# A change to a kernel

A Trainium2 kernel in raw Bass. Each change is traced through the code before it is run; then its result is given, and at the end why.

## The inputs

From the reference program:

~~~python
D_MODEL = 1024
BATCH = 1
SEQ = 256
DEPTH = 2
HEAD_DIM = 64
HEADS_A = 8
HEADS_B = 8
HEADS_C = 8
WIDTH = HEADS_A * HEAD_DIM
N_BRANCH = 3
ROPE_DIM = HEAD_DIM // 4
ROPE_THETA = 500000.0
MOBA_BLOCK = 256
MOBA_TOPK = 3
MOBA_Q_CHUNK = 32
IDX_HEADS = 8
IDX_DIM = 64
DSA_TOPK_MAX = 256
Q_BLOCK = 128
RMS_EPS = 1e-6
SECTION_SIZES = (
    WIDTH, WIDTH, WIDTH, WIDTH,
    WIDTH, WIDTH, WIDTH, WIDTH,
    WIDTH, WIDTH, WIDTH, WIDTH,
    IDX_HEADS * IDX_DIM, IDX_DIM, IDX_HEADS,
    HEADS_C,
    N_BRANCH * D_MODEL,
)
D_IN = sum(SECTION_SIZES)
SPLIT_POINTS = tuple(int(v) for v in np.cumsum(SECTION_SIZES)[:-1])
GRID_W = 64
CTX_LEN = 256
N_FOURIER_GROUPS = 4
FOURIER_GROUP_DIM = D_MODEL // 8
FOURIER_WIDTH = N_FOURIER_GROUPS * FOURIER_GROUP_DIM
N_SGU_HEADS = 4
SGU_HEAD_DIM = D_MODEL // 8
SGU_WIDTH = N_SGU_HEADS * SGU_HEAD_DIM
CHUNK = 128
EVEN_IN_WIDTH = FOURIER_WIDTH + 2 * SGU_WIDTH
EVEN_OUT_WIDTH = FOURIER_WIDTH + SGU_WIDTH
NA_HEADS = 16
def setup_inputs(seed=0):
    out = dict(first_inputs(seed))
    for name, value in second_inputs(seed + 1).items():
        if name != "x":
            out[name + "_2"] = value
    return out
def setup_inputs(seed=0):
    import zlib
    import numpy as np
    out = dict(_drawn_inputs(seed))
    spreads = {}
    factors = {'norm_gain': 3.842,
     'even_b_s_2': 3.418,
     'odd_q_g_2': 8.0,
     'odd_k_g_2': 8.0,
     'odd_rpb_2': 38.052,
     'ffn_conv_b_2': 8.0}
    for name, (base, spread) in spreads.items():
        noise = np.random.default_rng([zlib.crc32(name.encode()), seed]).standard_normal(out[name].shape)
        drawn = base * np.exp(spread * noise) if base else spread * noise
        out[name] = __import__('jax').numpy.asarray(drawn.astype(out[name].dtype))
    for name, factor in factors.items():
        out[name] = (out[name] * factor).astype(out[name].dtype)
    return out
~~~

## The kernel

This version passes the check below. Parts that the changes do not touch are left out, as marked.

~~~python
from contextlib import ExitStack
import numpy as np
import concourse.bass as bass
from concourse import mybir
F32 = mybir.dt.float32
F32R = mybir.dt.float32r
ALU = mybir.AluOpType
ACT = mybir.ActivationFunctionType
AX = mybir.AxisListType
P = 128
D = 1024
KC = D // P
SEQ = 256
CTX = 256
DEPTH = 2
# ... lines 16 to 21 left out
D_FF = 2816
FC = D_FF // P
# ... lines 24 to 29 left out
DMA_SCRATCH = 16 * 1024
SBUF_BYTES = 224 * 1024
SLOTS = 4
UNIT = 2048
BANKS = 3
ADA_COL = 256
SUM_COL = 384
ADA_AT = (0, 2, 4, 6, 8, 10, 12, 14, 16, 18, 20, 28)
PACK = len(ADA_AT)
# ... lines 39 to 44 left out
S_AT = 2 * (PACK - 1)
AHEAD = 2
ROWS = {}
# ... lines 48 to 50 left out
    ROWS[_name] = _n
    _n += _count
VROWS = 384
# ... lines 54 to 68 left out
    upto = (np.arange(2)[None, :, None] * P + i[:, None, None]) <= np.arange(SEQ)[None, None, :]
    t["upto"] = upto.astype(np.float32)
    pick = np.zeros((P, 8), np.float32)
# ... lines 72 to 106 left out
        self.layer = 0
    def step(self, *names):
        self.count[self.part] += 1
        for name in names:
            self.names[(self.part, name)] = self.count[self.part]
        return 1
# ... lines 113 to 130 left out
    def at(self, name, before=False):
        if before and self.part == "layer":
            return self.layer * self.total("layer") + (self.total("start") + self.known.get(("layer", name), 0))
        for part in (self.part, "layer", "start"):
            if (part, name) in self.known and not (before and part == "end"):
                return self.value(part, self.known[(part, name)])
        assert not self.known, name
        return 1
# ... lines 139 to 142 left out
SETS = {"a": 0, "b": 1, "c": 0}
# ... lines 144 to 149 left out
        for half in range(2):
# ... lines 151 to 156 left out
    order, ada = [], [0]
# ... lines 158 to 210 left out
ORDER = layer_order()
UNITS = [(kind, i) for what, *rest in ORDER if what == "unit" for kind, i in [rest]]
# ... lines 213 to 381 left out
def program(nc, ins, out, known):
    with ExitStack() as ctx:
        at = [DMA_SCRATCH]
# ... lines 385 to 392 left out
        def sem(name):
            return ctx.enter_context(nc.semaphore(name))
        raw = sb("raw", [P, SLOTS, UNIT])
        w_hi = sb("w_hi", [P, SLOTS, UNIT], F32R)
        w_lo = sb("w_lo", [P, SLOTS, UNIT], F32R, offset=DMA_SCRATCH)
        ada_raw = sb("ada_raw", [P, UNIT])
        ident = sb("ident", [P, P])
        ones = sb("ones", [P, P])
        vec = sb("vec", [P, VROWS])
# ... lines 402 to 404 left out
        x_t = sb("x_t", [P, KC, SEQ])
# ... lines 406 to 416 left out
        o_lo = sb("o_lo", [P, 12, SEQ], F32R)
        h = sb("h", [P, KC, SEQ])
        qk = [sb(f"qk{s}", [P, 8, SEQ]) for s in range(2)]
# ... lines 420 to 424 left out
        token_root1 = sb("token_root1", [P, 2])
# ... lines 426 to 431 left out
        rope = sb("rope", [P, 2, SEQ])
        causal = sb("causal", [P, 2, SEQ])
        upto = sb("upto", [P, 2, SEQ])
# ... lines 435 to 437 left out
        logf = sb("logf", [P, 2, P])
# ... lines 439 to 445 left out
        pick = sb("pick", [P, 8])
        pick_r = sb("pick_r", [P, 8], F32R)
        gain = sb("gain", [P, KC])
        gain_next = sb("gain_next", [P, KC])
        ada_sum = sb("ada_sum", [P, 256])
        add_parts = sb("add_parts", [P, 2 * PACK])
        s_cols = sb("s_cols", [P, KC, S_AT + 32])
        token_rstd1 = sb("token_rstd1", [P, 2])
        fbias = sb("fbias", [P, DEPTH, 8])
        fbias_now = sb("fbias_now", [P, 8])
# ... lines 456 to 464 left out
        s_f = sb("s_f", [P, 2, KC])
# ... lines 466 to 469 left out
        at[0] = base
# ... lines 471 to 532 left out
        x_in = h[:, :, :].rearrange("p c t -> p (c t)").rearrange("p (t f) -> p t f", t=2)
        vec_in = qk[0][:, 0:2, :].rearrange("p a b -> p (a b)")[:, 0:VROWS].rearrange("p (a b) -> p a b", a=3)
# ... lines 535 to 537 left out
        bank_s = bank("bank_s", [P, 4, SEQ])
        bank_t = bank("bank_t", [P, 4, P])
        bank_o = bank("bank_o", [P, 512])
        bank_m = bank("bank_m", [P, 512])
        pe_steps, act_steps, dve_steps, pool_steps = (sem(f"{n}_steps") for n in ("pe", "act", "dve", "pool"))
        raw_loaded = [sem(f"raw_loaded{s}") for s in range(SLOTS)]
# ... lines 544 to 550 stand in the diff
        ctx_loaded = sem("ctx_loaded")
        end_loaded = sem("end_loaded")
        ctx_ready = sem("ctx_ready")
        odd_loaded = sem("odd_loaded")
        bias_loaded = [sem(f"bias_loaded{n}") for n in range(3)]
        dve_start = sem("dve_start")
        x_gained, x_squared, first_lo = sem("x_gained"), sem("x_squared"), sem("first_lo")
        sp_passed, dve_passed, pe_passed = sem("sp_passed"), sem("dve_passed"), sem("pe_passed")
        pe_, act_, dve_, pool_ = (Steps(known.get(n)) for n in ("pe", "act", "dve", "pool"))
        every = (pe_, act_, dve_, pool_)
        def enter(part, layer=0):
# ... lines 562 to 593 left out
        def spread_bank(c):
            return [bank_s[:, 0:2, :].rearrange("p a k -> p (a k)"), bank_s[:, 2:4, :].rearrange("p a k -> p (a k)"),
                    bank_t[:, :, :].rearrange("p a b -> p (a b)"), bank_o][c % 4]
# ... lines 597 to 599 left out
        CONSTS = 6
        def late_value(t):
            return 16 * (LATE.index(t) // 2 + 1)
        @block.sync
        def _(sp):
# ... lines 605 to 613 stand in the diff
                def columns(c0, n):
# ... lines 615 to 622 stand in the diff
                        src = ins["w_branch"][layer:layer + 1, n].rearrange("l (c p) n -> (l p) c n", p=P)[
                            :, :, half * 512:half * 512 + 512]
                        dst = slot.rearrange("p (c n) -> p c n", c=4)
                    else:
                        dst = slot.rearrange("p (c n) -> p c n", c=KC)
                        if kind == "out":
                            src = ins["w_out"][layer:layer + 1].rearrange("l (c p) n -> (l p) c n", p=P)[
                                :, :, i * 256:i * 256 + 256]
                        elif kind == "gate":
                            src = columns(MERGE0 + i * 256, 256)
                        elif kind == "qi":
                            src = columns(Q_IDX0 + i * 256, 256)
# ... lines 635 to 640 stand in the diff
                                     ).then_inc(ctx_loaded, 16)
                        sp.dma_start(dft_c[:, :], ins["dft_c"]).then_inc(end_loaded, 16)
                        sp.dma_start(dft_t[:, :, :, :], ins["dft_t"]).then_inc(end_loaded, 16)
                        sp.dma_start(w_s[:, :, :], ins["w_s"].rearrange("g p q -> p g q")).then_inc(end_loaded, 16)
# ... lines 645 to 657 stand in the diff
            for u, (kind, i) in enumerate(END_UNITS):
                if u >= SLOTS:
                    sp.wait_ge(pe_steps, pe_.at(f"unit{u - SLOTS}"))
                else:
                    sp.wait_ge(pe_steps, pe_.at(f"unit{len(UNITS) + u - SLOTS}", before=True))
                if u in LATE_LOAD:
                    t = LATE_LOAD[u]
                    n = LATE.index(t)
                    if n == 0:
                        sp.wait_ge(pe_steps, pe_.at(f"ada{PACK - 1}", before=True))
                        sp.wait_ge(dve_steps, dve_.at(f"h2 lo011 {KC - 1}"))
# ... lines 669 to 671 left out
                    elif n > 1:
                        sp.wait_ge(dve_steps, dve_.at(f"late ada{LATE[n - 2]}"))
# ... lines 674 to 677 left out
                cols = slice(i * 256, i * 256 + 256)
                if kind in ("up0", "up1"):
                    src = ins["w_up"][int(kind[2])].rearrange("(c p) (g n) -> p c g n", p=P, g=2)
# ... lines 681 to 684 left out
                if kind in ("down0", "down1"):
                    grp, m = divmod(i, KC)
                    rows = slice(grp * (D_FF // 2), (grp + 1) * (D_FF // 2))
                    src = ins["w_down"][int(kind[4]), rows, m * P:m * P + P].rearrange("(c p) n -> p c n", p=P)
                    dst = slot[:, 0:FC // 2 * P].rearrange("p (c n) -> p c n", c=FC // 2)
                else:
                    dst = slot.rearrange("p (c n) -> p c n", c=KC)
# ... lines 692 to 694 left out
                    src = ins[name].rearrange("(c p) n -> p c n", p=P)[:, :, c0 + i * 256:c0 + i * 256 + 256]
                sp.dma_start(dst, src).then_inc(raw_loaded[u % SLOTS], 16)
            for n, (c0, c1) in enumerate(FINISH):
                cols = slice(c0 * P, c1 * P)
                sp.wait_ge(act_steps, act_.at(f"out{n}"))
                sp.dma_start(out.rearrange("o (t p) f -> p (o t) f", p=P)[:, :, cols], out_sb[:, :, cols]
                             ).then_inc(stored, 16)
            sp.wait_ge(stored, 16 * len(FINISH))
        @block.tensor
# ... lines 704 to 714 stand in the diff
                               bank_m[:, :].rearrange("p (j t) -> p j t", j=2)][b][:, j, t * P:t * P + P]
# ... lines 716 to 723 stand in the diff
                                                qk[0][:, j, t * P:t * P + P], ones[:, 0:1],
                                                start=j == 0, stop=j == 1)
                last.then_inc(pe_steps, pe_.step("sumsq"))
            for layer in range(DEPTH):
# ... lines 728 to 730 left out
                bank_m_read = []
                for what, *arg in ORDER:
                    if what == "unit":
# ... lines 734 to 740 stand in the diff
                        wl = w_lo[:, s, :].rearrange("p (c n) -> p c n", c=kcs)
                        hh, hl = (o_hi, o_lo) if kind in UNSCALED else (h_hi, h_lo)
                        if kind == "ga" and i == 0:
# ... lines 744 to 746 left out
                        for j in range(2 if kind == "branch" else 1):
# ... lines 748 to 753 left out
                            else:
                                pe.wait_ge(act_steps, act_.at(f"empty{b3}", before=k < BANKS))
                            if need:
                                pe.wait_ge(dve_steps, dve_.latest(*need))
                            need = []
                            if u == 0 or (kind, i) == ("out", 0):
                                ov = gb[:, :].rearrange("p (m t) -> p m t", m=2)
# ... lines 761 to 766 stand in the diff
                                        for n, (w, a) in enumerate(((wl, hh), (wh, hl), (wh, hh))):
                                            last = nc.tensor.matmul(ov[:, m, :], w[:, c, m * P:m * P + P], a[:, c, :],
                                                                    start=(m, c, n) == (0, 0, 0),
# ... lines 770 to 1043 left out
            for what, *arg in END:
                if what == "part":
# ... lines 1046 to 1088 left out
                    last.then_inc(pe_steps, pe_.step(f"job{k}", *([f"unit{u}"] if j == 1 else [])))
                elif what == "ctx turn":
                    b, = arg
                    if b == 0:
                        pe.wait_ge(ctx_ready, 8)
                        pe.wait_ge(dve_steps, dve_.at("masked15", before=True))
                        pe.wait_ge(act_steps, act_.at(f"turned15 {BATCHES[15][1]}", before=True))
                    if b == 3:
                        bank_empty(2)
                    for j in range(2):
                        for t in range(2):
                            last = nc.tensor.transpose(ctx_bank(b)[:, j, t * P:t * P + P],
                                                       c_n[:, t, (2 * b + j) * P:(2 * b + j + 1) * P], ident[:, :])
# ... lines 1102 to 1108 stand in the diff
                        for t in range(2):
                            for j in range(4):
                                last = nc.tensor.matmul(bank_o[:, SUM_COL + n + t:SUM_COL + n + t + 1],
                                                        parts[j][:, t * P:t * P + P], ones[:, 0:1],
                                                        start=j == 0, stop=j == 3)
                    last.then_inc(pe_steps, pe_.step("final sums"))
                elif what == "spread00":
                    pe.wait_ge(dve_steps, dve_.at("r12"))
                    pe.wait_ge(dve_steps, dve_.at("mod now", before=True))
# ... lines 1118 to 1280 left out
                elif what == "near turn":
                    b, = arg
                    pe.wait_ge(act_steps, act_.at(f"near exp{b}"))
                    for hf in range(2):
                        if b:
                            pe.wait_ge(act_steps, act_.at(f"near turned{b - 1} {hf}"))
                        for kt in range(2):
                            for e in range(2):
                                dst = bank_t[:, 2 * kt + e, :] if hf == 0 else lanes(bank_m)[:, 2 * kt + e, :]
# ... lines 1290 to 1292 left out
                elif what == "near values":
# ... lines 1294 to 1305 left out
                    for e in range(2):
                        last = nc.tensor.matmul(ob[64 * e:64 * e + 64, P:2 * P],
                                                near_inv[:, b % 4, e:e + 1].to_broadcast([P, HD]), ident[:, :],
                                                start=True, stop=True)
                    last.then_inc(pe_steps, pe_.step(f"near values{b}"))
                elif what == "finish" and arg[0] != 1:
                    finish(*arg)
        @block.scalar
# ... lines 1314 to 1327 stand in the diff
                nc.scalar.activation(qk[0][:, 2 * i:2 * i + 2, :], x_t[:, 2 * i:2 * i + 2, :], ACT.Square
                                     ).then_inc(act_steps, act_.step(f"squares{i}"))
            act.wait_ge(pe_steps, pe_.at("vec turned"))
# ... lines 1331 to 1336 stand in the diff
                    c = 2 * b + j
# ... lines 1338 to 1357 stand in the diff
                def high(u):
                    if u < AHEAD:
                        act.wait_ge(raw_loaded[u % SLOTS], loaded(u, layer + 1))
                    else:
                        act.wait_ge(raw_loaded[u % SLOTS], loaded(u, layer))
                    act.wait_ge(pe_steps, pe_.at(f"unit{(u - SLOTS) % len(UNITS)}", before=AHEAD <= u < SLOTS))
                    nc.scalar.activation(w_hi[:, u % SLOTS, :], raw[:, u % SLOTS, :], ACT.Copy
                                         ).then_inc(act_steps, act_.step(f"hi{u}"))
                u = 0
                for what, *arg in ORDER:
                    if what == "unit":
# ... lines 1369 to 1371 left out
                        for j in range(2 if kind == "branch" else 1):
                            k = JOBS[(kind, i, j)]
                            gb = bank_g[k % BANKS][:, :].rearrange("p (m t) -> p m t", m=2)
                            if kind == "qi":
                                dst = qk[1][:, 2 * i:2 * i + 2, :]
                            elif kind[0] == "q" or kind[0] == "k":
# ... lines 1378 to 1380 left out
                                dst = qk[SETS[kind[1]]][:, c:c + 2, :]
                            elif kind[0] == "v":
                                dst = v[SETS[kind[1]]][:, :, i * 256:i * 256 + 256]
                            elif kind == "gate":
# ... lines 1385 to 1388 left out
                                dst = gates[i - 8 if i >= 10 else i % 2]
# ... lines 1390 to 1399 left out
                            elif kind in UNSCALED and kind[0] == "v":
                                if kind == "va" and i == 0:
                                    act.wait_ge(dve_steps, dve_.at("token rstd"))
                                for t in range(2):
                                    nc.scalar.activation(dst[:, t, :], gb[:, t, :], ACT.Copy,
                                                         scale=token_rstd1[:, t:t + 1]
# ... lines 1406 to 1409 left out
                    elif what == "ada":
                        i, = arg
                        act.wait_ge(pe_steps, pe_.at(f"ada{i}"))
                        dst = ada_row[:, :]
                        if i == 0:
                            act.wait_ge(pe_steps, pe_.at("ada turn0", before=True))
                            dst = ada_sum[:, :]
                        elif i != 1:
                            act.wait_ge(pool_steps, pool_.at(f"ada sum{i - 1}"))
                        k = JOBS[("ada", i, 0)]
                        nc.scalar.activation(dst, bank_g[k % BANKS][:, 0:256], ACT.Copy
                                             ).then_inc(act_steps, act_.step(f"empty{k}", f"ada row{i}"))
                    elif what == "squares":
                        i, = arg
                        act.wait_ge(dve_steps, dve_.at(f"empty{JOBS[('out', i, 0)]}"))
                        squares(i)
                        if i >= 2:
                            high(i - 2)
                    elif what == "x gain":
# ... lines 1429 to 1435 stand in the diff
                                                     ).then_inc(act_steps, act_.step(f"x hi{c}"))
                            else:
                                nc.scalar.activation(y_sq[:, 1 if i else 0, c % 2, :], x_t[:, c, :], ACT.Square,
                                                     scale=gain_next[:, c:c + 1]
                                                     ).then_inc(act_steps, act_.step(f"x hi{c}"))
                    elif what == "ctx prep" and layer == DEPTH - 1:
                        i, = arg
                        if i == 0:
                            act.wait_ge(ctx_loaded, 16)
                            act.wait_ge(dve_steps, dve_.at("gated15"))
                            for t in range(2):
                                nc.scalar.activation(c_n[:, t, :], c_in[:, t, :], ACT.Square,
                                                     accum_out=token_root[:, 2 + t:3 + t]).then_inc(ctx_ready, 1)
                        elif i == 1:
                            act.wait_ge(ctx_ready, 2)
                            nc.scalar.activation(token_root[:, 2:4], token_root[:, 2:4], ACT.Sqrt, scale=1.0 / D,
                                                 bias=eps[:, 0:1]).then_inc(ctx_ready, 1)
                        else:
                            t = i - 2
                            act.wait_ge(ctx_ready, 6)
# ... lines 1456 to 1463 stand in the diff
                        act.wait_ge(pool_steps, pool_.at(f"ada sum{PACK - 1}", before=True))
                        nc.scalar.activation(w_small_hi[:, :, :], w_small[:, :, :], ACT.Copy
                                             ).then_inc(act_steps, act_.step("small hi"))
                    elif what == "spread":
                        act.wait_ge(pe_steps, pe_.at("spread"))
                        nc.scalar.activation(rstd_b[:, :], bank_o[:, 0:SEQ], ACT.Copy
                                             ).then_inc(act_steps, act_.step("rstd b"))
                    elif what == "h":
                        half, = arg
                        c = slice(4 * half, 4 * half + 4)
                        act.wait_ge(dve_steps, dve_.at(f"h{4 * half + 3}"))
                        if half == 0:
                            act.wait_ge(pe_steps, pe_.at(f"unit{len(UNITS) - 1}", before=True))
                        nc.scalar.activation(h_hi[:, c, :], h[:, c, :], ACT.Copy
                                             ).then_inc(act_steps, act_.step(f"h hi{half}"))
                    elif what == "small":
                        act.wait_ge(pe_steps, pe_.at("small"))
                        act.wait_ge(dve_steps, dve_.at("picked", before=True))
# ... lines 1482 to 1812 left out
        def _(pool):
            enter("start")
            pool.sem_inc(pool_steps, pool_.total("layer") or 1)
# ... lines 1816 to 1821 left out
            for layer in range(DEPTH):
# ... lines 1823 to 1825 left out
                for what, *arg in ORDER:
# ... lines 1827 to 1847 left out
                    before = "rope " + x
            enter("end")
            for what, *arg in END:
                if what == "near scores" and arg[0] % 2 == 0:
# ... lines 1852 to 1857 left out
                    ).then_inc(pool_steps, pool_.step(f"windowed{n}"))
                if what == "norm spread":
                    pool.wait_ge(act_steps, act_.at(f"rstd{arg[0]}{arg[1]}"))
                if what == "chunk" and by_pool(*arg):
                    tag, s_, c = arg
                    t = slice(s_ * SEQ, s_ * SEQ + SEQ)
                    nc.gpsimd.tensor_tensor(h2[:, c, t], x_streams[s_][:, c, :], m_rstd[:, t], ALU.mult
                                            ).then_inc(pool_steps, pool_.step(f"normed{tag}{s_} {c}"))
        @block.vector
        def _(dve):
            enter("start")
            dve.sem_inc(dve_steps, dve_.total("layer") or 1)
            own = lambda: dve.wait_ge(dve_steps, dve_.last())
            plain = lambda: dve.sem_inc(dve_passed, 1)
            def add_squares(i, n):
                if i > 1:
# ... lines 1874 to 1882 stand in the diff
                dve.wait_ge(act_steps, act_.at(f"hi{u}"))
                nc.vector.tensor_tensor(w_lo[:, u % SLOTS, :], raw[:, u % SLOTS, :],
                                        w_hi[:, u % SLOTS, :].bitcast(F32), ALU.subtract).then_inc(first_lo, 1)
# ... lines 1886 to 1910 stand in the diff
                def low(u):
                    dve.wait_ge(act_steps, act_.at(f"hi{u}"))
                    nc.vector.tensor_tensor(w_lo[:, u % SLOTS, :], raw[:, u % SLOTS, :],
                                            w_hi[:, u % SLOTS, :].bitcast(F32), ALU.subtract
                                            ).then_inc(dve_steps, dve_.step(f"lo{u}"))
                own()
                dve.wait_ge(x_gained, (layer + 1) * KC)
                nc.vector.tensor_copy(gain[:, :], vec[:, layer * KC + ROWS["norm_gain"]:layer * KC + ROWS["norm_gain"] + KC]
# ... lines 1919 to 1926 stand in the diff
                    own()
                    nc.vector.reciprocal(rowinv[:, :], rowsum[:, k % 2, :]).then_inc(dve_steps, dve_.step("rowinv"))
                    own()
                    pb = probs[k % 2][:, :, 0:nk]
                    nc.vector.tensor_tensor(pb, pb, rowinv[:, :].rearrange("p (s o) -> p s o", o=1).to_broadcast(
# ... lines 1932 to 1934 left out
                for what, *arg in ORDER:
                    if what == "unit":
# ... lines 1937 to 1942 left out
                        for j in range(2 if kind == "branch" else 1):
# ... lines 1944 to 1948 left out
                            if kind == "branch":
                                n, half = divmod(i, 2)
# ... lines 1951 to 1954 left out
                                dst = branch_y[:, :, :] if n else h[:, c:c + 2, :]
                                nc.vector.scalar_tensor_tensor(dst, gt, 1.0, gb, ALU.add, ALU.mult).then_inc(
# ... lines 1957 to 1961 left out
                            elif kind == "out":
                                own()
                                nc.vector.tensor_tensor(x_t[:, 2 * i:2 * i + 2, :], gb, x_t[:, 2 * i:2 * i + 2, :],
                                                        ALU.add).then_inc(dve_steps, dve_.step(f"empty{k}"))
                            else:
                                gg = g[SETS[kind[1]]][:, 2 * i:2 * i + 2, :]
                                dve.wait_ge(act_steps, act_.at(f"tanh{k}"))
                                nc.vector.scalar_tensor_tensor(gg, gg, 1.0, gb, ALU.add, ALU.mult).then_inc(
                                    dve_steps, dve_.step(f"empty{k}"))
                        u += 1
                    elif what == "sums" and arg[0]:
# ... lines 1973 to 1981 stand in the diff
                            first_low(i - 2)
                        elif i == 3:
                            first_low(0)
                            first_low(1)
                    elif what == "ctx prep" and layer == DEPTH - 1 and arg[0] == 1:
                        dve.wait_ge(ctx_ready, 3)
                        nc.vector.reciprocal(token_rstd[:, 2:4], token_root[:, 2:4]).then_inc(ctx_ready, 1)
                        n = ROWS["norm1"]
                        nc.vector.scalar_tensor_tensor(
                            m_gain[:, :, :], mod[:, 0, mod_col(1):mod_col(1) + KC, :], 1.0,
                            vec[:, n:n + KC].rearrange("p (c o) -> p c o", o=1).to_broadcast([P, KC, 2]),
                            ALU.add, ALU.mult).then_inc(ctx_ready, 1)
                        dve.wait_ge(ctx_ready, 5)
                        nc.vector.tensor_tensor(fg_gain[:, :], m_gain[:, :, 0], gain_next[:, :], ALU.mult
                                                ).then_inc(ctx_ready, 1)
# ... lines 1997 to 2003 stand in the diff
                            dve_steps, dve_.step("token rstd"))
                        dve.wait_ge(act_steps, act_.at("small hi"))
                        nc.vector.tensor_tensor(w_small_lo[:, :, :], w_small[:, :, :], w_small_hi[:, :, :].bitcast(F32),
# ... lines 2007 to 2015 stand in the diff
                        for c in range(4 * half, 4 * half + 4):
                            nc.vector.scalar_tensor_tensor(h[:, c, :], x_t[:, c, :], gain[:, c:c + 1],
                                                           rstd_b[:, :], ALU.mult, ALU.mult).then_inc(
                                dve_steps, dve_.step(f"h{c}"))
                    elif what == "h low":
                        half, = arg
                        c = slice(4 * half, 4 * half + 4)
                        dve.wait_ge(act_steps, act_.at(f"h hi{half}"))
                        nc.vector.tensor_tensor(h_lo[:, c, :], h[:, c, :], h_hi[:, c, :].bitcast(F32), ALU.subtract
# ... lines 2025 to 2030 stand in the diff
                                                    8 ** -0.5 * 64 ** -0.5, ALU.mult, ALU.mult
                                                    ).then_inc(dve_steps, dve_.step("w idx"))
                            nc.vector.scalar_tensor_tensor(w_f[:, t, 8:16], wf[:, t, 8:16], token_rstd1[:, t:t + 1],
                                                           fbias_now[:, :], ALU.mult, ALU.add).then_inc(
# ... lines 2035 to 2505 left out
    rows = np.stack([rpb[:, 4 + r:8 + r, :] for r in range(4)])
# ... lines 2507 to 2512 left out
        ins = {n: nc.dram_tensor(n, a.shape, mybir.dt.from_np(a.dtype), kind="ExternalInput").ap()
               for n, a in arrays.items()}
# ... lines 2515 to 2521 left out
~~~

## The check

Each version is built for the chip and then run in the instruction-level simulator with its race detector on. The run must end, and the outputs must be finite and agree with the reference within bounds. A version can fail by a data race, a semaphore race, a deadlock, NaN or inf, wrong values, a read of memory that it has not written, or a refusal by the build. The simulator fills memory that was never written with NaN and refuses most reads of bytes that still belong to an earlier tile.

## Change 1, to the kernel above

~~~diff
--- before.py
+++ after.py
@@ -544,7 +544,9 @@
         ada_loaded = sem("ada_loaded")
         late_loaded = (sem("late_loaded0"), sem("late_loaded1"))
         s_loaded = sem("s_loaded")
-        x_loaded = sem("x_loaded")
+        vec_loaded = sem("vec_loaded")
+        x_loaded = [sem(f"x_loaded{n}") for n in range(2)]
+        half_loaded, half_lo = sem("half_loaded"), sem("half_lo")
         consts_loaded = sem("consts_loaded")
         small_loaded = sem("small_loaded")
         stored = sem("stored")
@@ -605,9 +607,10 @@
             enter("start")
             def ada_columns(ly, n):
                 return ins["ada_w"][ly].rearrange("(c p) n -> p c n", p=P)[:, :, n * 256:n * 256 + 256]
-            sp.dma_start(ident[:, :], ins["ident"]).then_inc(x_loaded, 16)
-            sp.dma_start(vec_in, ins["vectors"].rearrange("(a p) f -> p a f", p=P)).then_inc(x_loaded, 16)
-            sp.dma_start(x_in, ins["x"][0].rearrange("(t p) f -> p t f", p=P)).then_inc(x_loaded, 16)
+            for n in range(2):
+                sp.dma_start(x_in[:, :, n * 512:n * 512 + 512],
+                             ins["x"][0].rearrange("(t p) f -> p t f", p=P)[:, :, n * 512:n * 512 + 512]
+                             ).then_inc(x_loaded[n], 16)
             for layer in range(DEPTH):
                 enter("layer", layer)
                 w_in_l = ins["w_in"][layer:layer + 1].rearrange("l (c p) n -> (l p) c n", p=P)
@@ -615,8 +618,9 @@
                     return w_in_l[:, :, c0:c0 + n]
                 for u, (kind, i) in enumerate(UNITS):
                     before = (u - SLOTS) % len(UNITS)
-                    sp.wait_ge(pe_steps, pe_.at(f"unit{before}", before=u < SLOTS))
-                    sp.sem_inc(sp_passed, 1)
+                    if layer or u >= SLOTS:
+                        sp.wait_ge(pe_steps, pe_.at(f"unit{before}", before=u < SLOTS))
+                        sp.sem_inc(sp_passed, 1)
                     slot = raw[:, u % SLOTS, :]
                     if kind == "branch":
                         n, half = divmod(i, 2)
@@ -635,6 +639,9 @@
                         else:
                             section = "abc".index(kind[1]) * 4 + "qkvg".index(kind[0])
                             src = columns(section * WIDTH + i * 256, 256)
+                    if (layer, u) == (0, 0):
+                        sp.dma_start(dst[:, 0:KC // 2, :], src[:, 0:KC // 2, :]).then_inc(half_loaded, 16)
+                        dst, src = dst[:, KC // 2:KC, :], src[:, KC // 2:KC, :]
                     sp.dma_start(dst, src).then_inc(raw_loaded[u % SLOTS], 16)
                     if u == 41 and layer == DEPTH - 1:
                         sp.dma_start(c_in[:, :, :], ins["ctx"][0].rearrange("(t p) f -> p t f", p=P)
@@ -645,13 +652,23 @@
                         for r in (0, 32):
                             sp.dma_start(b_s[r:r + 1, :, :], ins["b_s"].rearrange("(o g) p -> o g p", o=1)
                                          ).then_inc(end_loaded, 16)
-                    if u == 1:
-                        sp.wait_ge(pe_steps, pe_.at("small", before=True))
+                    if u == (1 if layer else 2):
+                        if layer:
+                            sp.wait_ge(pe_steps, pe_.at("small", before=True))
                         sp.dma_start(w_small[:, :, :], columns(K_IDX0, 80)).then_inc(small_loaded, 16)
+                        if layer == 0:
+                            for dst, src in ((rope[:, :, :], ins["rope"]), (causal[:, :, :], ins["causal"]),
+                                             (upto[:, :, :], ins["upto"]), (pick[:, :], ins["pick"]),
+                                             (add_parts[:, :], ins["add_parts"]),
+                                             (fbias[:, :, :].rearrange("p l h -> p (l h)"),
+                                              ins["forget_bias"].rearrange("(o l) h -> o (l h)", o=1
+                                                                           ).to_broadcast([P, DEPTH * 8]))):
+                                sp.dma_start(dst, src).then_inc(consts_loaded, 16)
                     for n, slot_n in enumerate(ADA_AT):
-                        if u == min(slot_n + 2, len(UNITS) - 1):
-                            sp.wait_ge(pe_steps, pe_.at(f"ada{(n - 1) % PACK}", before=n == 0))
-                            sp.sem_inc(sp_passed, 1)
+                        if u == (1 if (layer, n) == (0, 0) else min(slot_n + 2, len(UNITS) - 1)):
+                            if layer or n:
+                                sp.wait_ge(pe_steps, pe_.at(f"ada{(n - 1) % PACK}", before=n == 0))
+                                sp.sem_inc(sp_passed, 1)
                             sp.dma_start(ada_raw[:, :].rearrange("p (c n) -> p c n", c=KC),
                                          ada_columns(*divmod(layer * PACK + n, MOD_UNITS))).then_inc(ada_loaded, 16)
             enter("end")
@@ -704,11 +721,13 @@
         def _(pe):
             enter("start")
             pe.sem_inc(pe_steps, pe_.total("layer") or 1)
-            pe.wait_ge(x_loaded, 16 * 3)
+            pe.wait_ge(vec_loaded, 16 * 2)
             for a in range(3):
                 last = nc.tensor.transpose(bank_t[:, a, :], vec_in[:, a, :], ident[:, :])
             last.then_inc(pe_steps, pe_.step("vec turned"))
             for b in range(4):
+                if b % 2 == 0:
+                    pe.wait_ge(x_loaded[b // 2], 16)
                 for j in range(2):
                     for t in range(2):
                         dst = [bank_s[:, 0:2, :], bank_s[:, 2:4, :], bank_o[:, :].rearrange("p (j t) -> p j t", j=2),
@@ -716,8 +735,13 @@
                         last = nc.tensor.transpose(dst, x_in[:, t, (2 * b + j) * P:(2 * b + j + 1) * P], ident[:, :])
                 last.then_inc(pe_steps, pe_.step(f"x turned{b}"))
             def sum_squares(layer):
+                if layer == 0:
+                    pe.wait_ge(act_steps, act_.at("vec"))
+                    nc.tensor.matmul(bank_t[:, 0, 0:1], ones[:, :], ones[:, 0:1], start=True, stop=True
+                                     ).then_inc(pe_steps, pe_.step("sumsq"))
+                    return
                 pe.wait_ge(dve_steps, dve_.at("gated15", before=True))
-                pe.wait_ge(x_squared, layer * 3 + 3)
+                pe.wait_ge(x_squared, layer * 3)
                 for t in range(2):
                     for j in range(2):
                         last = nc.tensor.matmul(bank_o[:, SUM_COL + t:SUM_COL + t + 1],
@@ -734,7 +758,9 @@
                         kind, i = arg
                         s = u % SLOTS
                         need = [f"lo{u}"] if u >= AHEAD else []
-                        if u < AHEAD:
+                        if (layer, u) == (0, 0):
+                            pe.wait_ge(half_lo, 1)
+                        elif u < AHEAD:
                             pe.wait_ge(first_lo, layer * AHEAD + (u + 1))
                         kcs = 4 if kind == "branch" else KC
                         wh = w_hi[:, s, :].rearrange("p (c n) -> p c n", c=kcs)
@@ -761,6 +787,8 @@
                                 for c in range(KC):
                                     if u == 0:
                                         pe.wait_ge(x_gained, layer * KC + (c + 1))
+                                        if (layer, c) == (0, KC // 2):
+                                            pe.wait_ge(first_lo, 1)
                                     elif c % 2 == 0:
                                         pe.wait_ge(dve_steps, dve_.at(f"merged lo{c // 2}"))
                                     for m in range(2):
@@ -1102,7 +1130,7 @@
                     last.then_inc(pe_steps, pe_.step(f"ctx turn{b}"))
                 elif what == "final sums":
                     pe.wait_ge(dve_steps, dve_.at("gated15", before=True))
-                    pe.wait_ge(x_squared, 10)
+                    pe.wait_ge(x_squared, 7)
                     pe.wait_ge(act_steps, act_.at("squares3", before=True))
                     for n, parts in ((2, [y_sq[:, a, j, :] for a in range(2) for j in range(2)]),
                                      (0, [qk[0][:, j, :] for j in (0, 1, 6, 7)])):
@@ -1314,14 +1342,8 @@
         def _(act):
             enter("start")
             act.sem_inc(act_steps, act_.total("layer") or 1)
-            act.dma_start(rope[:, :, :], ins["rope"]).then_inc(consts_loaded, 16)
-            act.dma_start(causal[:, :, :], ins["causal"]).then_inc(consts_loaded, 16)
-            act.dma_start(upto[:, :, :], ins["upto"]).then_inc(consts_loaded, 16)
-            act.dma_start(pick[:, :], ins["pick"]).then_inc(consts_loaded, 16)
-            act.dma_start(add_parts[:, :], ins["add_parts"]).then_inc(consts_loaded, 16)
-            act.dma_start(fbias[:, :, :].rearrange("p l h -> p (l h)"),
-                         ins["forget_bias"].rearrange("(o l) h -> o (l h)", o=1).to_broadcast([P, DEPTH * 8])
-                         ).then_inc(consts_loaded, 16)
+            act.dma_start(ident[:, :], ins["ident"]).then_inc(vec_loaded, 16)
+            act.dma_start(vec_in, ins["vectors"].rearrange("(a p) f -> p a f", p=P)).then_inc(vec_loaded, 16)
             x_banks = [bank_s[:, 0:2, :], bank_s[:, 2:4, :], bank_o[:, :].rearrange("p (j t) -> p j t", j=2),
                        bank_m[:, :].rearrange("p (j t) -> p j t", j=2)]
             def squares(i):
@@ -1331,6 +1353,13 @@
             nc.scalar.activation(vec[:, :].rearrange("p (a b) -> p a b", a=3), bank_t[:, 0:3, :], ACT.Copy
                                  ).then_inc(act_steps, act_.step("vec"))
             act.wait_ge(act_steps, act_.last())
+            cc = vec[:, ROWS["c"]:ROWS["c"] + 16].rearrange("p (s c) -> p s c", s=2)
+            nc.scalar.activation(s_f[:, :, :], cc, ACT.Tanh, scale=0.5).then_inc(act_steps, act_.step("s tanh"))
+            act.wait_ge(pool_steps, pool_.at("s cols"))
+            act.wait_ge(dve_start, 1)
+            for s in range(2):
+                nc.scalar.activation(s_cols[:, :, S_AT + s], s_f[:, s, :], ACT.Copy, scale=0.5
+                                     ).then_inc(act_steps, act_.step("s cols"))
             for b in range(4):
                 act.wait_ge(pe_steps, pe_.at(f"x turned{b}"))
                 for j in range(2):
@@ -1338,20 +1367,18 @@
                     n = ROWS["norm_gain"] + c
                     nc.scalar.activation(o_hi[:, c, :], x_banks[b][:, j, :], ACT.Copy, scale=vec[:, n:n + 1]
                                          ).then_inc(act_steps, act_.step(f"x hi{c}"))
-                if b % 2 == 0:
-                    act.wait_ge(raw_loaded[b // 2], 16)
-                    nc.scalar.activation(w_hi[:, b // 2, :], raw[:, b // 2, :], ACT.Copy
-                                         ).then_inc(act_steps, act_.step(f"hi{b // 2}"))
-            cc = vec[:, ROWS["c"]:ROWS["c"] + 16].rearrange("p (s c) -> p s c", s=2)
-            nc.scalar.activation(s_f[:, :, :], cc, ACT.Tanh, scale=0.5).then_inc(act_steps, act_.step("s tanh"))
-            for i in range(4):
-                act.wait_ge(dve_start, i + 1)
-                squares(i)
-            act.wait_ge(pool_steps, pool_.at("s cols"))
-            act.wait_ge(dve_start, 5)
-            for s in range(2):
-                nc.scalar.activation(s_cols[:, :, S_AT + s], s_f[:, s, :], ACT.Copy, scale=0.5
-                                     ).then_inc(act_steps, act_.step("s cols"))
+                if b % 2:
+                    n = b // 2
+                    act.wait_ge(raw_loaded[0] if n else half_loaded, 16)
+                    half = slice(n * UNIT // 2, (n + 1) * UNIT // 2)
+                    nc.scalar.activation(w_hi[:, 0, half], raw[:, 0, half], ACT.Copy
+                                         ).then_inc(act_steps, act_.step(f"first hi{n}"))
+            for t in range(2):
+                nc.scalar.activation(qk[0][:, 4 * t:4 * t + 4, :].rearrange("p a t -> p (a t)"), x_in[:, t, :],
+                                     ACT.Square, accum_out=token_root1[:, t:t + 1]
+                                     ).then_inc(act_steps, act_.step("x rows"))
+            act.wait_ge(raw_loaded[1], 16)
+            nc.scalar.activation(w_hi[:, 1, :], raw[:, 1, :], ACT.Copy).then_inc(act_steps, act_.step("hi1"))
             for layer in range(DEPTH):
                 enter("layer", layer)
                 act_.again()
@@ -1429,7 +1456,7 @@
                         i, = arg
                         act.wait_ge(dve_steps, dve_.at(f"empty{JOBS[('out', i, 0)]}"))
                         if layer == DEPTH - 1 and i >= 2:
-                            act.wait_ge(x_squared, 2 * i + 4)
+                            act.wait_ge(x_squared, 2 * i + 1)
                         for c in (2 * i, 2 * i + 1):
                             if layer < DEPTH - 1:
                                 nc.scalar.activation(o_hi[:, c, :], x_t[:, c, :], ACT.Copy, scale=gain_next[:, c:c + 1]
@@ -1456,8 +1483,12 @@
                             nc.scalar.activation(c_n[:, t, :], c_in[:, t, :], ACT.Copy,
                                                  scale=token_rstd[:, 2 + t:3 + t]).then_inc(ctx_ready, 1)
                     elif what == "sumsq":
-                        act.wait_ge(pe_steps, pe_.at("sumsq"))
-                        nc.scalar.activation(token_root1[:, :], bank_o[:, SUM_COL:SUM_COL + 2], ACT.Sqrt,
+                        if layer:
+                            act.wait_ge(pe_steps, pe_.at("sumsq"))
+                        else:
+                            act.wait_ge(act_steps, act_.at("x rows"))
+                        nc.scalar.activation(token_root1[:, :], bank_o[:, SUM_COL:SUM_COL + 2] if layer else
+                                             token_root1[:, :], ACT.Sqrt,
                                              scale=1.0 / D, bias=eps[:, 0:1]).then_inc(act_steps, act_.step("root"))
                         act.wait_ge(small_loaded, layer * 16 + 16)
                         act.wait_ge(pe_steps, pe_.at("small", before=True))
@@ -1874,9 +1905,9 @@
                     dve.wait_ge(x_squared, n)
                 to = qk[0][:, 0:2, :]
                 nc.vector.tensor_tensor(to, to, qk[0][:, 2 * i:2 * i + 2, :], ALU.add).then_inc(x_squared, 1)
-            def x_low(c, gains):
+            def x_low(c, gains, src):
                 dve.wait_ge(act_steps, act_.at(f"x hi{c}"))
-                nc.vector.scalar_tensor_tensor(o_lo[:, c, :], x_t[:, c, :], gains[:, c:c + 1],
+                nc.vector.scalar_tensor_tensor(o_lo[:, c, :], src, gains[:, c:c + 1],
                                                o_hi[:, c, :].bitcast(F32), ALU.mult, ALU.subtract
                                                ).then_inc(x_gained, 1)
             def first_low(u):
@@ -1886,25 +1917,21 @@
             x_banks = [bank_s[:, 0:2, :], bank_s[:, 2:4, :], bank_o[:, :].rearrange("p (j t) -> p j t", j=2),
                        bank_m[:, :].rearrange("p (j t) -> p j t", j=2)]
             n = ROWS["norm_gain"]
-            for b in range(4):
-                dve.wait_ge(act_steps, act_.at(f"x hi{2 * b + 1}"))
-                nc.vector.tensor_copy(x_t[:, 2 * b:2 * b + 2, :], x_banks[b]).then_inc(dve_start, 1)
-                dve.wait_ge(dve_start, b + 1)
-                for c in (2 * b, 2 * b + 1):
-                    x_low(c, vec[:, n:n + KC])
-                if b == 0:
-                    first_low(0)
             dve.wait_ge(act_steps, act_.at("s tanh"))
             cc = vec[:, ROWS["c"]:ROWS["c"] + 16].rearrange("p (s c) -> p s c", s=2)
             nc.vector.scalar_tensor_tensor(s_f[:, :, :], s_f[:, :, :], 1.0, cc, ALU.add, ALU.mult
                                            ).then_inc(dve_start, 1)
-            first_low(1)
-            dve.wait_ge(act_steps, act_.at("squares3"))
-            for i in (1, 2, 3):
-                add_squares(i, i - 1)
-            dve.wait_ge(pool_steps, pool_.at("logf"))
-            dve.wait_ge(consts_loaded, 16 * CONSTS)
-            nc.vector.tensor_copy(pick_r[:, :], pick[:, :]).then_inc(dve_start, 1)
+            for c in range(KC):
+                x_low(c, vec[:, n:n + KC], x_banks[c // 2][:, c % 2, :])
+                if c % 4 == 3:
+                    half = slice(c // 4 * UNIT // 2, (c // 4 + 1) * UNIT // 2)
+                    dve.wait_ge(act_steps, act_.at(f"first hi{c // 4}"))
+                    nc.vector.tensor_tensor(w_lo[:, 0, half], raw[:, 0, half], w_hi[:, 0, half].bitcast(F32),
+                                            ALU.subtract).then_inc(first_lo if c // 4 else half_lo, 1)
+            for b in range(4):
+                nc.vector.tensor_copy(x_t[:, 2 * b:2 * b + 2, :], x_banks[b]).then_inc(dve_start, 1)
+                if b == 1:
+                    first_low(1)
             for layer in range(DEPTH):
                 enter("layer", layer)
                 dve_.again()
@@ -1919,8 +1946,6 @@
                                       ).then_inc(dve_steps, dve_.step("gain"))
                 nc.vector.tensor_copy(gain_next[:, :], vec[:, layer * KC + (ROWS["norm_gain"] + KC):layer * KC + (ROWS["norm_gain"] + KC) + KC]
                                       ).then_inc(dve_steps, dve_.step("gain next"))
-                nc.vector.tensor_copy(fbias_now[:, :], fbias[:, layer:layer + 1, :]
-                                      ).then_inc(dve_steps, dve_.step("fbias"))
                 def normalize(k):
                     nk = P * (BATCHES[k][1] + 1)
                     dve.wait_ge(act_steps, act_.at(f"exp{k}"))
@@ -1973,9 +1998,9 @@
                         i, = arg
                         dve.wait_ge(act_steps, act_.at(f"squares{i}"))
                         if layer < DEPTH - 1:
-                            add_squares(i, layer * 3 + 2 + i)
+                            add_squares(i, i - 1)
                         elif i < 3:
-                            add_squares(i, 4 + 2 * i)
+                            add_squares(i, 1 + 2 * i)
                             nc.vector.tensor_tensor(y_sq[:, 0, :, :], y_sq[:, 0, :, :], y_sq[:, 1, :, :], ALU.add
                                                     ).then_inc(x_squared, 1)
                         if layer < DEPTH - 1 and i >= 2:
@@ -1997,7 +2022,7 @@
                     elif what == "x gain" and layer < DEPTH - 1:
                         own()
                         for c in (2 * arg[0], 2 * arg[0] + 1):
-                            x_low(c, gain_next)
+                            x_low(c, gain_next, x_t[:, c, :])
                     elif what == "sumsq":
                         dve.wait_ge(act_steps, act_.at("root"))
                         nc.vector.reciprocal(token_rstd1[:, :], token_root1[:, :]).then_inc(
@@ -2007,9 +2032,15 @@
                                                 ALU.subtract).then_inc(dve_steps, dve_.step("small lo"))
                     elif what == "spread":
                         dve.wait_ge(act_steps, act_.at("rstd b"))
+                        if layer == 0:
+                            dve.wait_ge(consts_loaded, 16 * CONSTS)
                         nc.vector.tensor_tensor(rope_r[:, :, :], rope[:, :, :],
                                                 rstd_b[:, :].rearrange("p (o t) -> p o t", o=1).to_broadcast([P, 2, SEQ]),
                                                 ALU.mult).then_inc(dve_steps, dve_.step("rope r"))
+                        nc.vector.tensor_copy(fbias_now[:, :], fbias[:, layer:layer + 1, :]
+                                              ).then_inc(dve_steps, dve_.step("fbias"))
+                        if layer == 0:
+                            nc.vector.tensor_copy(pick_r[:, :], pick[:, :]).then_inc(dve_start, 1)
                     elif what == "h":
                         half, = arg
                         own()
@@ -2025,6 +2056,7 @@
                                                 ).then_inc(dve_steps, dve_.step(f"h lo{half}"))
                     elif what == "small turn":
                         dve.wait_ge(pe_steps, pe_.at("small turn"))
+                        dve.wait_ge(dve_steps, dve_.at("fbias"))
                         wf = bank_o[:, 0:32].rearrange("p (t n) -> p t n", t=2)
                         for t in range(2):
                             nc.vector.tensor_scalar(w_f[:, t, 0:8], wf[:, t, 0:8], token_rstd1[:, t:t + 1],
~~~

### Trace

1. Hunks in order.
- Semaphores: `x_loaded` becomes two; `vec_loaded`, `half_loaded`, `half_lo` are added.
- SP start: `x_in` is loaded in two column halves; `ident` and `vec_in` leave this queue.
- SP units: the PE wait and `sp_passed` go away for layer 0, u < 4. Unit 0 is loaded in halves. `w_small` moves to u == 2 in layer 0 with the six constants. Ada 0 moves to u == 1.
- PE: waits on `vec_loaded` and `x_loaded[b // 2]`; layer 0 `sumsq` becomes a dummy matmul into `bank_t`; unit 0 waits `half_lo`, then `first_lo`.
- `x_squared` thresholds drop by 3 (PE, ACT, DVE).
- ACT start: issues two DMAs, moves the s columns first, makes `w_hi[:, 0]` in halves, and gets token sums by `accum_out` into `token_root1`. Layer 0 `sumsq` reads those.
- DVE start: `x_low` reads PSUM; the `x_t` copies follow; the `logf` and constants waits are removed. `fbias_now` and `pick_r` move to "spread"; "small turn" gains a wait.

2. Input loads. PE waits `vec_loaded` for 32, which two DMAs of 16 supply, both needed in full. Transposes for b = 0, 1 read columns 0..511, after `x_loaded[0]`; b = 2, 3 read 512..1023, after `x_loaded[1]`. Each semaphore has a single DMA, so a partial count cannot stand for the other one.

3. Unit 0 halves. The slot is [P, 8, 256] and UNIT is 2048, so c = 0..3 is columns 0..1023. ACT waits `half_loaded` 16 after x hi3, then `raw_loaded[0]` 16 after x hi7. DVE at c = 3 waits "first hi0" and increments `half_lo`; at c = 7 it waits "first hi1" and increments `first_lo` to 1. `first_low(1)` makes it 2. PE reads c = 0..3 after `half_lo`, and waits `first_lo` 1 at c = 4. `w_lo` sits at DMA_SCRATCH, seemingly over `raw`; the subtract is then in place, per half, while the second DMA touches only the other half. Layer 1 needs 3 and 4, supplied by `first_low(0)` and `first_low(1)` in "sums". The counts fit.

4. Does the start deadlock? ACT: vec, s tanh, a wait on pool "s cols", then `dve_start` 1. DVE's first act is to wait "s tanh" and write `s_f` with `dve_start`. That precedes its first `x_low`, so no cycle forms unless the pool waits for something later; its start lines 1816 to 1821 are left out. ACT's halves need only SP loads, and SP has no PE wait for u < 4 in layer 0.

5. `dve_start` totals. Old: four copies, `s_f` as 5, `pick_r` as 6. New: `s_f` as 1, copies 2..5, `pick_r` as 6. A hidden wait for 6 still means `pick_r`. ACT's printed wait for 1 can only be met by `s_f`.

6. `x_squared`. Layer 0: i = 1, 2, 3 give 1, 2, 3, with `add_squares` waits of 1 and 2. Layer 1 PE `sumsq` waits 3. Then i = 1 gives 4 and 5; i = 2 waits 5 and gives 6, 7; ACT waits 2i + 1 = 5 for i = 2 and 7 for i = 3; final sums wait 7. Nothing is left over or short.

7. Token sums. `x_in[:, t, :]` holds 1024 features of token t*128 + p, and the Square's `accum_out` gives [P, 1], the same quantity the ones matmul gave. Output `qk[0][:, 4t:4t+4, :]` is 4*256 = 1024 elements. It overwrites `vec_in`, whose transposes ended before "vec". `x_in` is fully loaded because ACT has waited "x turned3". The root waits "x rows", whose recorded count is the second one. `h`, which shares bytes with `x_in`, is rewritten by DVE only after "rstd b", later on ACT than the squares. This closes.

8. Dummy matmul. It writes `bank_t[:, 0, 0:1]`; the only earlier reader is the vec copy, and `act_.at("vec")` is waited. The writer of `ones` is left out. The value is read by nobody printed in layer 0.

9. PSUM reads by two engines. `x_banks[b]` is 2*256*4 = 2048 bytes, one bank. DVE `x_low(0)` waits x hi0 and reads `x_banks[0][:, 0, :]`, while ACT goes on to x hi1, reading `x_banks[0][:, 1, :]`. Nothing orders those two. Formerly DVE waited for x hi{2b+1}. The Trainium skill's PSUM page says that ScalarE and VectorE reads of one bank and quadrant collide on the chip, reads against reads included. Here the bytes differ and neither access writes, so there is no data hazard in the ordinary sense; whether the simulator's detector counts read against read is not shown. This remains a real doubt, at c = 0, 2, 4 and 6 alike.

10. Are the banks still held for the late copies? `x_t` copies come after all eight `x_low`, so `x_gained` no longer covers them. Unit 0 writes `bank_g`. Unit 1 needs `first_lo` 2, after copies 0 and 1; copies 2 and 3 of `bank_o` and `bank_m` follow. Unit 2 needs "lo2" from DVE's layer part, behind all copies in a strict FIFO. The spread into `bank_o` needs "token rstd", a later DVE step too. The ada turns read the sum of the whole pack, judging by `ada sum{i - 1}`, so they come late. The exact PE lines are left out; the printed ones show no early write.

11. Read of `x_t` by DVE "h". The copies signal only `dve_start`, but "h" does `own()` on a later `dve_steps` value. With in-order instructions in between, that completion lies behind the copies.

12. Constants. `rope` is first read in "spread", after `consts_loaded` 96, and `fbias` and `pick` follow in that branch. "small turn" waits "fbias", which is sound if "spread" precedes it in ORDER; that list is left out. Other readers of `upto`, `causal` and `add_parts` are hidden. Six DMAs give exactly 96.

13. The removed "logf" wait. ACT waits "s cols", which now precedes x hi0 and so DVE's and PE's layer work. If the `logf` memset precedes that pool step the order holds; the lines are left out. `eps` also has no printed pool wait on ACT but "s cols" before the root, which hints that this step is late in the pool's start.

14. Legality. `x_low` has one PSUM input, one SBUF input and a [P, 1] scalar: allowed. The removed SP waits covered raw slots, `w_small` and `ada_raw`, which have no user before their first load.

15. Weighing. All printed counts, halves and values agree. The riskiest new access is `x_low` reading a PSUM bank that ACT still reads; for the data it is closed by `dve.wait_ge(act_steps, act_.at(f"x hi{c}"))`, but not for the bank. Second come the hidden order of `logf` and the constants' other readers. The forecast is a pass, with a data race by bank conflict as the main alternative.

Verdict before the run: it passes the check (chance of passing: 63 in 100).

### Result

The version failed with a data race.

~~~text
PsumBankConflict: PSUM bank conflict (core 0): DVE READ(bank_s) and the earlier Activation READ(bank_s) both use PSUM bank 3, partitions 0-31, and nothing orders them: the earlier instruction is Activation instruction #8 and engine DVE is only synchronized with Activation instructions through #7.
Prior Instruction I-14630 : ACT Activation out=[dt.float32r@o_hi_65_set+256:[[3072, 128], [1, 256]]] in=[dt.float32@bank_s_set+256:[[1024, 128], [1, 256]], 0, dt.float32@vec_55_set+1:[[384, 128], [1, 1]], 0] func=ActivationFunctionType.Copy  update:S[act_steps]++1
Current Instruction I-17037 : DVE TensorScalarPtr wait:S[act_steps]>=216 out=[dt.float32r@o_lo_68_set:[[3072, 128], [1, 256]]] in=[dt.float32@bank_s_set:[[1024, 128], [1, 256]], dt.float32@vec_55_set:[[384, 128], [1, 1]], dt.float32@o_hi_65_set:[[3072, 128], [1, 256]]] op0=AluOpType.mult reverse0=False op1=AluOpType.subtract reverse1=False apply_transpose=False is_tensor_scalar_addr=False is_scalar_tensor_tensor=True is_tensor_tensor_scan=False negate_second_output=False  update:S[x_gained]++1
~~~

## Trying a fix

Step 9 found this: Activation #8 is x hi1, reading `bank_s` at +256; DVE's `x_low(0)` is ordered only through #7, x hi0. Before each even c, DVE must wait for x hi{c + 1}; this also covers c = 2, 4 and 6. The layer's `x_low` reads SBUF.

~~~diff
--- before.py
+++ after.py
@@ -1923,4 +1923,6 @@
                                            ).then_inc(dve_start, 1)
             for c in range(KC):
+                if c % 2 == 0:
+                    dve.wait_ge(act_steps, act_.at(f"x hi{c + 1}"))
                 x_low(c, vec[:, n:n + KC], x_banks[c // 2][:, c % 2, :])
                 if c % 4 == 3:
~~~

ACT's two reads of each bank now complete before DVE's first read of it, and the late `x_t` copies follow. ACT reaches x hi{c + 1} without needing the `x_low` that is held, so no cycle arises and no count changes. The remaining risk is a second fault in left-out lines: the `sp_passed` totals, the order of `logf`, or a reader of the constants that relied on the removed start waits. A pass is somewhat more likely than not. Chance of passing: 66 in 100.

The patched version passed the check.

The run confirms that the wait removes the reported conflict and that no later fault stops the check; the patched version was not run on a chip. The patch cures the fault. It gives up only the overlap of an even-numbered `x_low` with ACT's x hi{c + 1} and keeps the rest of the change. The forecast's doubts about `sp_passed`, `logf` and the constants were guesses at left-out lines; the check reported no fault there.

## Why change 1 failed

The deciding rule is on the Trainium skill's PSUM page: two engines may not be in one bank and quadrant at the same time, reads against reads included, whichever columns they touch. Before the change, DVE waited for `x hi{2 * b + 1}` ahead of its first read of each bank, and `x_low` then read `x_t` in SBUF. The page measured error 1004 and wrong data where such accesses overlapped, so a chip would likely be harmed too.

The trace in hindsight. Step 9 found the exact pair, the missing order and the old wait, and listed c = 0, 2, 4 and 6 correctly. It then weighed the fault too lightly: "there is no data hazard in the ordinary sense". The page it cited says that colliding reads mostly get wrong data, so disjoint bytes and the absence of a write do not help.

It also left open whether the detector counts two reads; the message shows that it does. By the page's rule the missing order was already a fault before the run.

Step 15 repeated the slip. It called the access closed for the data by the wait on `x hi{c}`, conceded that the bank was not closed, and still forecast a pass.

The recounts of steps 3, 5 and 6 hold: `first_lo` reaches 2 for layer 0's unit 1, `dve_start` reaches 6, and `x_squared` reaches 7.

To carry over. When a change makes VectorE read a PSUM tile directly that ScalarE also reads, check that each ScalarE access to the same bank and 32-partition quadrant is ordered before or after that read, whatever columns it touches; two reads already conflict.
